# A change to a kernel

A Trainium2 kernel in raw Bass. Each change is traced through the code before it is run; then its result is given, and at the end why.

## The inputs

From the reference program:

~~~python
D_MODEL = 1024
BATCH = 1
SEQ = 256
DEPTH = 1
D_MIX = 2 * D_MODEL
ATTN_WIDTH = D_MIX // 2
SB_HEAD_DIM = 64
SB_HEADS = ATTN_WIDTH // SB_HEAD_DIM
SB_BLOCK = 128
SSD_WIDTH = D_MIX - ATTN_WIDTH
SSD_HEAD_DIM = 64
SSD_HEADS = SSD_WIDTH // SSD_HEAD_DIM
SSD_GROUPS = 2
SSD_STATE = 128
SSD_CONV_K = 4
SSD_CHUNK = 128
SSD_CONV_CH = SSD_WIDTH + 2 * SSD_GROUPS * SSD_STATE
IN_SPLITS = (ATTN_WIDTH, ATTN_WIDTH, ATTN_WIDTH, SSD_WIDTH, SSD_WIDTH,
             SSD_GROUPS * SSD_STATE, SSD_GROUPS * SSD_STATE, SSD_HEADS)
D_IN = sum(IN_SPLITS)
MEM_LEN = 256
XA_HEADS = 4
XA_HEAD_DIM = D_MODEL // XA_HEADS
D_FF = 2816
EPS = 1e-6
ATTN_HEADS = 8
ATTN_KV_HEADS = 2
ATTN_GROUP = ATTN_HEADS // ATTN_KV_HEADS
ATTN_HEAD_DIM = 64
ATTN_WIDTH_2 = ATTN_HEADS * ATTN_HEAD_DIM
KV_WIDTH = ATTN_KV_HEADS * ATTN_HEAD_DIM
WINDOW = 128
ATTN_BLOCK = 128
HGRN_HEADS = 4
HGRN_DK = 128
HGRN_DV = 128
HGRN_WIDTH = HGRN_HEADS * HGRN_DK
HGRN_V_WIDTH = HGRN_HEADS * HGRN_DV
def setup_inputs(seed=0):
    out = dict(first_inputs(seed))
    for name, value in second_inputs(seed + 1).items():
        if name != "x":
            out[name + "_2"] = value
    return out
def setup_inputs(seed=0):
    import zlib
    import numpy as np
    out = dict(_drawn_inputs(seed))
    spreads = {}
    factors = {'ffn1_pre_g': 2.783,
     'ffn1_post_g': 3.715,
     'conv_b': 3.043,
     'ssd_norm_g': 3.923,
     'attn_norm_g': 4.078,
     'mix_post_g': 3.105,
     'xa_pre_g': 3.593,
     'xa_post_g': 3.559,
     'ffn2_pre_g': 4.792,
     'ffn2_post_g': 16.88,
     'norm_mix_g_2': 5.718,
     'attn_sinks_2': 109.515,
     'hgrn_lb_logits_2': 8.0,
     'hgrn_norm_g_2': 8.0,
     'norm_ffn_g_2': 31.904,
     'norm_final_g_2': 23.091}
    for name, (base, spread) in spreads.items():
        noise = np.random.default_rng([zlib.crc32(name.encode()), seed]).standard_normal(out[name].shape)
        drawn = base * np.exp(spread * noise) if base else spread * noise
        out[name] = __import__('jax').numpy.asarray(drawn.astype(out[name].dtype))
    for name, factor in factors.items():
        out[name] = (out[name] * factor).astype(out[name].dtype)
    return out
~~~

## The kernel

This version passes the check below. Parts that the changes do not touch are left out, as marked.

~~~python
import collections
import math
from contextlib import ExitStack
import concourse.bass as bass
from concourse import mybir
F32 = mybir.dt.float32
U32 = mybir.dt.uint32
I32 = mybir.dt.int32
F32R = mybir.dt.float32r
ALU = mybir.AluOpType
ACT = mybir.ActivationFunctionType
AX = mybir.AxisListType
P = 128
D = 1024
T = 256
EPS = 1e-6
NRAW = 4
# ... lines 18 to 29 left out
        self.engine, self.own, self.n, self.met, self.named = engine, own, 0, {}, {}
    def wait_ge(self, sem, value):
        if self.met.get(sem, 0) < value:
            self.met[sem] = value
            self.engine.wait_ge(sem, value)
    def mark(self, name=""):
        self.n += 1
        self.named.setdefault(name, []).append(self.n)
        return 1
    def nth(self, name, k):
        return self.named[name][k - 1] if k > 0 else 0
# ... lines 41 to 43 left out
def weight_plan(A):
# ... lines 45 to 63 left out
    first["mem"] = len(plan)
    plan.append(A["mem"][0].rearrange("(h p) d -> p h d", p=P))
# ... lines 66 to 90 left out
def body(nc, ctx, A, out):
    S = Signals(nc, ctx)
# ... lines 93 to 95 left out
    def sb(name, shape, dt=F32):
        return ctx.enter_context(nc.sbuf_tensor(name, shape, dt))
# ... lines 98 to 107 left out
    RAW = sb("RAW", [P, NRAW, 2048])
    with ExitStack() as early:
        YY, XH, XL = [early.enter_context(nc.sbuf_tensor(n, [P, k, T], F32R)) for n, k in (("YY", 32), ("XH", 8), ("XL", 8))]
# ... lines 111 to 113 left out
    bank = [ps[:, i, :] for i in range(8)]
    pair = [ps[:, 2 * i:2 * i + 2, :].rearrange("p a b -> p (a b)") for i in range(4)]
    xn_ps = (pair[3], pair[0])
    NT = (XH[:, :, :], XL[:, :, :])
# ... lines 118 to 133 left out
    def heads(v, n):
        return v.rearrange("p (h d) -> p h d", h=n)
    col, n_rows1 = {}, 0
    GAINS = (("ffn1_pre_g", 8), ("mix_pre_g", 8), ("xa_pre_g", 8), ("mem_g", 8), ("ffn2_pre_g", 8),
             ("norm_mix_g_2", 8), ("norm_ffn_g_2", 8), ("attn_norm_g", 8), ("ssd_norm_g", 8), ("conv_b", 12),
             ("hgrn_norm_g_2", 1))
    for name, n in GAINS:
        col[name] = n_rows1
        n_rows1 += n
    for i in range(4):
        col["conv_w%d" % i] = 112 + 12 * i
    def pg(name, c):
        return PG[:, col[name] + c:col[name] + c + 1]
    ROWS = ("ffn1_post_g", "mix_post_g", "xa_post_g", "ffn2_post_g", "norm_ffn_g_2", "norm_final_g_2")
    dtb, alog, dsk, sink = sm(16), sm(16), sm(16), sm(8)
    ssq, rs, msq, half_c, eps_c = sm(2), sm(2), sm(2), sm(16), sm(1)
    ssm, msm, rsm = sm(2), sm(2), sm(2)
    dt, adt, na, dtmp = two(sm(32)), two(sm(32)), sm(16), two(sm(32))
    wdec, eacs = sm(16), sm(16)
    ss2, ms2, rs2 = sm(4), sm(4), sm(4)
    scr = [[sm(8) for _ in range(4)] for _ in range(2)]
    assert smallat[0] <= 512
    sqb = small[:, 256:512]
    sg = [ar(256 * i, 256) for i in range(4)]
    sgu = [ar(1024 + 256 * i, 256) for i in range(4)]
# ... lines 159 to 164 stand in the diff
    V = Y = XN
    ee = [ar(12298 + 384 * i, 384) for i in range(2)]
    sp_ = [ar(13066 + 384 * i, 384) for i in range(2)]
    at_ = [ar(13834 + 384 * i, 384) for i in range(2)]
    kTm = [four(GB[:, 0, :]), ar(6144, 4, 256)]
    Vm = [ar(7168, 2, 512), ar(2048, 2, 512)]
    M0 = RAW[:, first["mem"] % NRAW, :].rearrange("p (h d) -> p h d", h=2)
    cb = ar(13322, 4, P)
    Mb = [ar(2048 + 512 * i, 4, P) for i in range(2)]
    xw, st = ar(0, D), ar(1024, D)
    Lb = [ar(3072 + 512 * i, 4, P) for i in range(2)]
    Gb = [ar(12298 + 512 * i, 4, P) for i in range(2)]
    tmp = ar(13834, 512)
    qTm = ar(8192, 8, 256)
    Sx = [ar(10240 + 1024 * i, 4, 256) for i in range(2)]
    pT = ar(12288, 8, 256)
    oT = catB
    bias = ar(10752, 8, 256)
    di = AR[:, 12800:13056].bitcast(I32)
    df, ng = ar(13056, 256), ar(13312, 256)
    aq, ak, av = ar(0, 4, 256), ar(1024, 256), ar(1280, 2, 128)
    hq, kn, lf, hv, hg = ar(1536, 4, 256), ar(2560, 2, 512), ar(3584, 2, 512), ar(4608, 2, 512), ar(5632, 4, 256)
    eb, kinv, kd, aT = ar(6656, 4, 256), ar(7680, 4, 256), ar(8704, 2, 512), ar(9728, 2, 4, P)
    ga, gh = ar(10752, 8, 256), ar(2560, 8, 256)
    ST = ar(12800, 2, 4, P)
    S0, S1 = ar(6656, 8, 128), ar(7680, 8, 256)
    pT2 = ar(9728, 8, 3, P)
    ya, yh = (YY[:, 0:4, :], YY[:, 4:8, :]), (YY[:, 8:12, :], YY[:, 12:16, :])
# ... lines 193 to 218 left out
    NORM = {n: i for i, n in enumerate(("ffn1_pre", "ffn1_post", "mix_pre", "mem", "ssd", "ssd1", "mix_post", "xa_pre",
# ... lines 220 to 222 left out
    TURN = {"ffn1": 0, "mix": 1, "mem": 2, "xa": 3, "ffn2": 4, "mix2": 5, "peer": 6}
    ACC = {"ffn1": 0, "w_out": 11, "wo": 19, "ffn2": 23}
    ACC_END = {"ffn1": 11, "mix": 19, "xa": 23, "ffn2": 34}
    MEM = first["mem"]
# ... lines 227 to 230 left out
    WBUF += [tuple(YY[:, a:a + 8, :].rearrange("p a b -> p (a b)") for a in (b, b + 8)) for b in (16, 0)]
# ... lines 232 to 239 left out
    at_bank = {}
# ... lines 241 to 281 left out
    def pe_program():
# ... lines 283 to 290 left out
        ball, b47, b03, b45 = ring(*range(8)), ring(4, 5, 6, 7), ring(0, 1, 2, 3), ring(4, 5)
        zb, yb, b67 = ring(0, 1, 2, 3), ring(6, 7), ring(6, 7)
        def mm(out_, lhsT, rhs, start, stop=True):
            return nc.tensor.matmul(out_, lhsT, rhs, start=start, stop=stop, skip_group_check=True)
        def mm3(out_, w, x, start, stop):
            mm(out_, w[0], x[0], start, False)
            mm(out_, w[0], x[1], False, False)
            return mm(out_, w[1], x[0], False, stop)
        def mm3x(out_, w, x, start, stop):
            mm(out_, x[0], w[0], start, False)
            mm(out_, x[1], w[0], False, False)
            return mm(out_, x[0], w[1], False, stop)
# ... lines 303 to 312 left out
        def xtok(x, c, half):
            return [v[:, c, half * 128:half * 128 + 128] for v in x]
# ... lines 315 to 321 left out
        def nat2(i, w, nt, done, n):
            for half in range(2):
                for c in range(8):
                    pe.wait_ge(S["turned"], 4 * nt + c // 2 + 1)
                    ins = mm3x(bank[i][:, half * 256:half * 256 + 256], wcols(w, c, 0, 256), xtok(NT, c, half),
# ... lines 327 to 336 left out
        def accumulate(name, jp, total, x, at, ready, n):
# ... lines 338 to 343 left out
            for half in range(2):
                for jj in range(2):
                    for nb in range(2):
                        ins = mm3x(bank[2 * half + nb], wcols(w, jj, nb * 512, 512), xtok(x, at + jj, half),
                                   jp == 0 and jj == 0, jp == total - 1 and jj == 1)
                ins.then_inc(pe.own, pe.mark("acc"))
        def turn(src, name, ready, n, banks):
            q = TURN[name]
            for pr in range(4):
                i = at_bank["turn", q, pr] = banks()
                pe.wait_ge(*freed[i])
                pe.wait_ge(S[ready], n)
                pe.wait_ge(S["const"], 6)
                for cc in range(2):
                    for half in range(2):
                        c = 2 * pr + cc
                        ins = nc.tensor.transpose(bank[i][:, cc * 256 + half * 128:cc * 256 + half * 128 + 128],
                                                  src[:, half, c * 128:(c + 1) * 128], ident)
                ins.then_inc(pe.own, pe.mark("tr"))
                freed[i] = (S["turned"], 4 * q + pr + 1)
        def ffn(name, nt):
            f = 0 if name == "ffn1" else 1
            def down(i):
                v = YY[:, 4 * (i % 3):4 * (i % 3) + 4, :]
                accumulate(name, i, NFF, (v[:, 0:2, :], v[:, 2:4, :]), 0, "gsplit", 22 * f + 2 * i + 2)
            for i in range(NFF):
                bb = [b47(), b47()]
# ... lines 371 to 395 left out
        turn(XN, "ffn1", "xn", 2 * PRE["ffn1"] + 2, ball)
        ffn("ffn1", TURN["ffn1"])
        nt = TURN["mix"]
        turn(XN, "mix", "xn", 2 * PRE["mix"] + 2, ball)
# ... lines 400 to 405 left out
        def at_sum(j):
# ... lines 407 to 410 left out
            mm(bank[7][:, 0:256], ones, sqb, j == 0, j == 7).then_inc(pe.own, pe.mark("att_sum"))
            freed[7] = (S["rb_sqrt"], 1)
        def at_values(h):
# ... lines 414 to 418 left out
            mm(bank[6][o:o + 64, 0:256], V[:, 0, 64 * h:64 * h + 64], at_[i][:, 0:256], True)
            mm(bank[6][o:o + 64, 128:256], V[:, 1, 64 * h:64 * h + 64], at_[i][:, 256:384], False).then_inc(pe.own, pe.mark("att_pv"))
            if i:
                freed[6] = (S["att_sq"], h // 2 + 1)
        def at_logs(h):
            z = bank[at_bank["att", h]]
            pe.wait_ge(S["sp_masked"], h + 1)
            mm(z[:, 0:256], negtri, sp_[h % 2][:, 0:256], False)
            mm(z[:, 128:256], negones, sp_[h % 2][:, 256:384], False)
            mm(z[:, 256:384], negtri, sp_[h % 2][:, 256:384], False).then_inc(pe.own, pe.mark("att_log"))
            freed[at_bank["att", h]] = (S["a_exp"], h + 1)
        def at_scores(h):
            i = at_bank["att", h] = zb()
            o = 64 * (h % 2)
            pe.wait_ge(*freed[i])
            pe.wait_ge(S["q_out"], 4)
            pe.wait_ge(S["k_out"], 4)
            mm(bank[i][:, 0:256], kT[o:o + 64, h // 2, 0:128], qT[o:o + 64, h // 2, :], True)
            mm(bank[i][:, 256:384], kT[o:o + 64, h // 2, 128:256], qT[o:o + 64, h // 2, 128:256],
               False).then_inc(pe.own, pe.mark("att_z"))
        def attend(i):
            if 0 <= i - 3 < 8:
                at_sum(i - 3)
            for h in (2 * i - 4, 2 * i - 3):
                if 0 <= h < 16:
                    at_values(h)
            for h in (2 * i - 2, 2 * i - 1):
                if 0 <= h < 16:
                    at_logs(h)
            for h in (2 * i, 2 * i + 1):
                if h < 16:
                    at_scores(h)
        for j in product(nat2, 4, nt, b45, "win", 12, lambda j: (S["z_out"], j + 1)):
            attend(j)
        for j in product(tile2, 6, nt, b45, "win", 16, lambda j: (S["x_out"], 2 * j + 2)):
# ... lines 454 to 466 stand in the diff
        def kv(n, banks):
            for _ in product(tile2 if n < 4 else nat2, 1, TURN["mem"], banks, "kv_mm", n, lambda j: (S["kv_out"], n + 1)):
                pass
        attend(10)
# ... lines 471 to 477 stand in the diff
                for r in range(2):
                    ins = nc.tensor.transpose(bank[i][:, half * 256 + r * 128:half * 256 + r * 128 + 128],
                                              xc[:, 2 * q + r, half * 128:half * 128 + 128], ident)
            ins.then_inc(pe.own, pe.mark("xt"))
            freed[i] = (S["xt_out"], q + 1)
        i = at_bank["xt", 4] = b47()
        pe.wait_ge(*freed[i])
        for g in range(2):
            ins = nc.tensor.transpose(bank[i][:, g * 128:g * 128 + 128], xc[:, 8 + g, 0:128], ident)
        ins.then_inc(pe.own, pe.mark("xt"))
        freed[i] = (S["xt_out"], 5)
        i = at_bank["da"] = b47()
        pe.wait_ge(*freed[i])
        pe.wait_ge(S["dt"], 1)
        mm(bank[i][:, 0:16], tri_le, adt[:, 1, :], True)
        mm(bank[i][:, 16:32], tri_gt, adt[:, 0, :], False).then_inc(pe.own, pe.mark("da_mm"))
        freed[i] = (S["da"], 1)
        i = at_bank["cb"] = b47()
        pe.wait_ge(*freed[i])
        for c in range(2):
            for g in range(2):
                ins = mm(bank[i][:, (2 * c + g) * 128:(2 * c + g) * 128 + 128], xc[:, 8 + g, c * 128:c * 128 + 128],
                         xc[:, 10 + g, c * 128:c * 128 + 128], True)
        ins.then_inc(pe.own, pe.mark("cb_mm"))
        freed[i] = (S["cb"], 1)
        accumulate("w_out", 0, 8, catA, 0, "catA", 2)
        for g in range(2):
            i = at_bank["st", g] = b47()
# ... lines 506 to 508 left out
            mm(bank[i], bn[:, g * 128:g * 128 + 128], xw[:, g * 512:g * 512 + 512], True).then_inc(pe.own, pe.mark("st_mm"))
            freed[i] = (S["st"], g + 1)
        def decays(n):
            i = at_bank["dec", n] = b45()
            pe.wait_ge(S["mb"], n + 1)
            pe.wait_ge(*freed[i])
            for r in range(4):
                ins = mm(bank[i][:, r * 128:r * 128 + 128], Mb[n % 2][:, r, :], tri_le, True)
            ins.then_inc(pe.own, pe.mark("dec_mm"))
            freed[i] = (S["dec"], n + 1)
        def within(n):
# ... lines 520 to 526 left out
            for r in range(4):
                h = 8 * g + 4 * hq_ + r
                ins = mm(bank[i][:, (h % 8) * 64:(h % 8) * 64 + 64], Gb[n % 2][:, r, :], xn[:, c, h * 64:h * 64 + 64], True)
            ins.then_inc(pe.own, pe.mark("y_mm"))
            freed[i] = (S["y_add"], n // 2 + 1)
        def carried(i):
# ... lines 533 to 535 left out
            b = at_bank["off", g] = b45()
            pe.wait_ge(*freed[b])
            pe.wait_ge(S["st"], g + 1)
            mm(bank[b], xc[:, 10 + g, 128:256], st[:, g * 512:g * 512 + 512], True).then_inc(pe.own, pe.mark("off_mm"))
            freed[b] = (S["off"], g + 1)
        def turn_y(i):
            c, g = i // 2, i % 2
            b = at_bank["yt", i] = b45()
# ... lines 544 to 551 left out
        for n in range(8):
            if n < 7:
                decays(n + 1)
            if n % 2:
                kv(2 + n // 2, b45)
# ... lines 557 to 570 left out
        kv(6, b47)
        kv(7, b47)
        turn(XN, "xa", "xn", 2 * PRE["xa"] + 2, b47)
        for _ in product(tile2, 4, TURN["xa"], ball, "xq_mm", 0, lambda j: (S["xq"], j + 1)):
            pass
        for half in range(2):
            for hp in range(2):
# ... lines 578 to 581 left out
                for r in range(2):
                    h = 2 * hp + r
                    for d in range(2):
                        ins = mm(bank[i][:, r * 256:r * 256 + 256], qTm[:, 2 * h + d, half * 128:half * 128 + 128],
# ... lines 586 to 588 left out
        for h in range(4):
# ... lines 590 to 602 left out
            for d in range(2):
                for m in range(2):
                    ins = mm(bank[i][:, d * 256:d * 256 + 256],
# ... lines 606 to 613 left out
        turn(XN, "ffn2", "xn", 2 * PRE["ffn2"] + 2, ball)
        ffn("ffn2", TURN["ffn2"])
        nt = TURN["mix2"]
        turn(XN, "mix2", "xn", 2 * PRE["mix2"] + 2, ball)
# ... lines 618 to 624 left out
        for half in range(2):
            for c in range(8):
                ins = mm3x(bank[i][:, 256 + half * 128:384 + half * 128], wcols(w, c, 128, 128), xtok(NT, c, half),
# ... lines 628 to 640 left out
        for h in range(8):
# ... lines 642 to 646 left out
            mm(bank[i][:, 0:128], aq[o:o + 64, j, 0:128], ak[o:o + 64, 0:128], True)
            mm(bank[i][:, 128:384], aq[o:o + 64, j, 128:256], ak[o:o + 64, 0:256], False).then_inc(pe.own, pe.mark("s_mm"))
# ... lines 649 to 667 left out
        for jp in range(2):
# ... lines 669 to 672 left out
            for r in range(2):
                for q in range(2):
                    h = 2 * (2 * jp + r) + q
                    o, g, c0 = 64 * q, h // 4, r * 256
                    mm(bank[i][o:o + 64, c0:c0 + 128], av[:, 0, g * 64:g * 64 + 64], pT2[:, h, 2, :], r == 0)
                    mm(bank[i][o:o + 64, c0 + 128:c0 + 256], av[:, 0, g * 64:g * 64 + 64], pT2[:, h, 0, :], False)
                    ins = mm(bank[i][o:o + 64, c0 + 128:c0 + 256], av[:, 1, g * 64:g * 64 + 64], pT2[:, h, 1, :], False)
            ins.then_inc(pe.own, pe.mark("ya_mm"))
            freed[i] = (S["ya"], jp + 1)
        for jp in range(2):
# ... lines 683 to 685 left out
            for r in range(2):
                h = 2 * jp + r
                for half in range(2):
                    ins = mm(bank[i][:, r * 256 + half * 128:r * 256 + half * 128 + 128],
# ... lines 690 to 702 left out
        for half in range(2):
            i = at_bank["g", half] = ball()
            pe.wait_ge(*freed[i])
            mm(bank[i], bt_gt, lf[:, half, :], True).then_inc(pe.own, pe.mark("g_mm"))
            freed[i] = (S["kd_e"], half + 1)
        def additions(c):
# ... lines 709 to 712 left out
            for h in range(4):
                ins = mm(bank[c % 4][:, h * 128:h * 128 + 128], kd[r:r + 32, half, h * 128:h * 128 + 128],
# ... lines 715 to 717 left out
        def across(c):
            pe.wait_ge(S["state"], c)
            for h in range(4):
                c0 = (h % 2) * 256 + 32 * c
                ins = mm(bank[4 + h // 2][:, c0:c0 + 32], ST[:, (c - 1) % 2, h, :], hq[:, h, 32 * c:32 * c + 32], False)
# ... lines 723 to 725 left out
        for half in range(2):
# ... lines 727 to 729 left out
            for h in range(4):
                ins = mm(bank[half][:, h * 128:h * 128 + 128], kinv[:, h, half * 128:half * 128 + 128],
# ... lines 732 to 738 left out
        for h in range(4):
            for half in range(2):
                c0 = (h % 2) * 256 + half * 128
                mm(bank[4 + h // 2][:, c0:c0 + 128], hv[:, half, h * 128:h * 128 + 128], aT[:, half, h, :], c0 == 0)
# ... lines 743 to 751 left out
        for jp in range(2):
            pe.wait_ge(*freed[2 + jp])
            pe.wait_ge(S["ob_sq"], jp + 1)
            mm(bank[2 + jp], ones, JA[:, 512 * jp:512 * jp + 512], True).then_inc(pe.own, pe.mark("ob_sum"))
# ... lines 756 to 775 left out
        def add_h(half):
            pe.wait_ge(S["post"], 2 * POST["ffn2"] + 2)
            for nb in range(2):
                pe.wait_ge(*freed[2 * half + nb])
                mm(bank[2 * half + nb], ident, H[:, half, nb * 512:nb * 512 + 512], True, False)
        def out_half(half, jp, end):
            w = operand(W2[jp], 2)
            for jj in range(2):
                for nb in range(2):
                    ins = mm3x(bank[2 * half + nb], wcols(w, jj, nb * 512, 512), xtok(NT, 2 * jp + jj, half),
                               False, end and jj == 1)
            ins.then_inc(pe.own, pe.mark("out%d" % half))
        def turn_half(half):
            for q in range(2):
                i = at_bank["turn_half", half, q] = b45()
# ... lines 791 to 810 left out
        def scores(i, halves, banks):
# ... lines 812 to 815 left out
            for half in halves:
                for r in range(2):
                    c0 = half * 256 + r * 128
                    ins = mm(bank[b][:, c0:c0 + 128], qp[:, 2 * (i % 2) + r, half * 128:half * 128 + 128],
# ... lines 820 to 822 left out
        def first_query(i, half, w, banks):
            b = at_bank["pq", i, half] = banks()
            pe.wait_ge(*freed[b])
            for r in range(2):
                for c in range(8):
                    pe.wait_ge(S["turned"], 4 * TURN["peer"] + 2 * half + c // 4 + 1)
                    ins = mm3(bank[b][:, r * 128:r * 128 + 128], wcols(w, c, r * 128, 128), xtok(NT, c, half),
# ... lines 830 to 860 left out
        def item(j):
# ... lines 862 to 873 left out
            for nb in range(2):
                ins = mm(bank[4 + 2 * half + nb], diag[nd % 8], spots[s][:, nb * 512:nb * 512 + 512], lead,
# ... lines 876 to 896 left out
    def act_program():
        cursor = [0]
        def hi():
            k = DVE_HI.stop if cursor[0] in DVE_HI else cursor[0]
            cursor[0] = k + 1
            n = load_of(k)
            v, kt = raw_view(n)
            act.wait_ge(S["raw%d" % (n % NRAW)], raw_at[n])
            if before_in_buf(k) is not None:
                act.wait_ge(pe.own, pe.nth(*gone[before_in_buf(k)]))
            nc.scalar.activation(conv(0, k, kt), v, ACT.Copy).then_inc(act.own, act.mark("hi"))
        def square(name, half, src, to, sem, n, junk=JA):
# ... lines 909 to 919 left out
        def turn(name, gain):
            q = TURN[name]
            for pr in range(4):
                b = bank[at_bank["turn", q, pr]]
                act.wait_ge(pe.own, pe.nth("tr", 4 * q + pr + 1))
                act.wait_ge(S["pg"], 1)
                for cc in range(2):
                    c = 2 * pr + cc
                    ins = nc.scalar.activation(XH[:, c, :], b[:, cc * 256:cc * 256 + 256], ACT.Copy,
                                               scale=pg(gain, c) if gain else 1.0)
                ins.then_inc(act.own, act.mark("tr_hi"))
        def ffn(f):
            for i in range(NFF):
# ... lines 933 to 935 left out
                hi()
                hi()
                for r in range(2):
# ... lines 939 to 943 left out
                    act.wait_ge(S["gated"], J + 1)
                    if i >= 3:
                        act.wait_ge(pe.own, pe.nth("acc", 2 * (ACC["ffn2" if f else "ffn1"] + i - 3) + 2))
                    nc.scalar.activation(YY[:, 4 * (i % 3) + r, :], sgu[j % 4], ACT.Copy).then_inc(act.own, act.mark("ghi"))
                if i:
                    hi()
            hi()
        nc.scalar.dma_start(H[:, 1, :], A["x"][0, P:2 * P, :]).then_inc(S["x1"], 16)
        square("ffn1_pre", 0, H[:, 0, :], ssq[:, 0:1], S["x0"], 16)
        square("ffn1_pre", 1, H[:, 1, :], ssq[:, 1:2], S["x1"], 16)
        hi()
        turn("ffn1", "ffn1_pre_g")
        for v, name, n in ((dtb, "dt_bias", 16), (alog, "a_log", 16), (dsk, "d_skip", 16), (sink, "attn_sinks_2", 8)):
            nc.scalar.dma_start(v, A[name][0].unsqueeze(0).broadcast_to([P, n])).then_inc(S["head_rows"], 16)
        nc.scalar.dma_start(LB[:, :, :], A["hgrn_lb_logits_2"].unsqueeze(0).broadcast_to([P, 2, 512])).then_inc(S["head_rows"], 16)
        ffn(0)
        postnorm("ffn1")
        prenorm("mix", 2 * POST["ffn1"] + 1)
        nc.scalar.dma_start(wdt, A["w_in"][0].rearrange("(c p) n -> p c n", p=P)[:, :, 5632:5648]).then_inc(S["wdt"], 16)
        turn("mix", "mix_pre_g")
        for j in range(4):
            hi()
            act.wait_ge(pe.own, pe.nth("win", j + 1))
            nc.scalar.activation(qT[:, 2 * j:2 * j + 2, :], two(bank[at_bank["win", j]]), ACT.Copy,
# ... lines 968 to 973 stand in the diff
                    act.wait_ge(pe.own, pe.nth("att_pv", h + 1))
                    nc.scalar.activation(qT[:, h // 2, :], bank[6][:, 0:256], ACT.Copy)
                    act.wait_ge(pe.own, pe.nth("att_sum", h // 2))
                    nc.scalar.activation(sqb, bank[6][:, 0:256], ACT.Square).then_inc(S["att_sq"], 1)
            for h in (2 * i - 2, 2 * i - 1):
                if 0 <= h < 16:
                    act.wait_ge(pe.own, pe.nth("att_log", h + 1))
                    act.wait_ge(pe.own, pe.nth("att_pv", h - 1))
                    nc.scalar.activation(at_[h % 2], bank[at_bank["att", h]][:, 0:384], ACT.Exp).then_inc(S["a_exp"], 1)
            if i >= 8:
                return
            ns = []
            for h in (2 * i, 2 * i + 1):
                e = ee[h % 2]
                act.wait_ge(pe.own, pe.nth("att_z", h + 1))
                act.wait_ge(S["sp_pos"], h - 1)
                nc.scalar.activation(e, bank[at_bank["att", h]][:, 0:384], ACT.Abs).then_inc(act.own, act.mark())
                act.wait_ge(act.own, act.n)
                nc.scalar.activation(e, e, ACT.Exp, scale=-1.0).then_inc(act.own, act.mark())
                ns.append(act.n)
            for h, n in zip((2 * i, 2 * i + 1), ns):
                act.wait_ge(act.own, n)
                nc.scalar.activation(ee[h % 2], ee[h % 2], ACT.Ln, bias=1.0).then_inc(act.own, act.mark("att_ln"))
        for j in range(4):
            act.wait_ge(pe.own, pe.nth("win", 12 + j + 1))
            nc.scalar.activation(Z[:, :, 256 * j:256 * j + 256], two(bank[at_bank["win", 12 + j]]),
                                 ACT.Copy).then_inc(S["z_out"], 1)
            attend(j)
        act.wait_ge(S["pad"], 1)
        for j in range(6):
            for r in range(2):
                c = 2 * j + r
                act.wait_ge(pe.own, pe.nth("win", 16 + j + 1))
                act.wait_ge(S["conv"], c - 2)
                nc.scalar.activation(xraw[c % 3][:, 3:259], bank[at_bank["win", 16 + j]][:, r * 256:r * 256 + 256],
                                     ACT.Copy).then_inc(S["x_out"], 1)
            attend(4 + j)
        for half in range(2):
# ... lines 1012 to 1032 stand in the diff
        nc.scalar.activation(xc[:, 0:8, :], xc[:, 0:8, :], ACT.Silu).then_inc(S["x_silu"], 1)
        act.wait_ge(pe.own, pe.nth("att_sum", 8))
        act.wait_ge(S["const"], 15)
        nc.scalar.activation(sqb, bank[7][:, 0:256], ACT.Sqrt, scale=1.0 / D, bias=eps_c).then_inc(S["rb_sqrt"], 1)
        hi()
        kv(1)
        for q in range(4):
            act.wait_ge(pe.own, pe.nth("xt", q + 1))
            nc.scalar.activation(xn[:, :, q * 256:q * 256 + 256], two(bank[at_bank["xt", q]]), ACT.Copy).then_inc(S["xt_out"], 1)
        act.wait_ge(pe.own, pe.nth("xt", 5))
        nc.scalar.activation(bn, bank[at_bank["xt", 4]][:, 0:256], ACT.Copy).then_inc(S["xt_out"], 1)
        act.wait_ge(pe.own, pe.nth("da_mm", 1))
        nc.scalar.activation(eacs, bank[at_bank["da"]][:, 0:16], ACT.Exp)
        nc.scalar.activation(wdec, bank[at_bank["da"]][:, 16:32], ACT.Exp).then_inc(S["da"], 1)
        for j in range(8):
            act.wait_ge(S["an"], j + 1)
            nc.scalar.activation(catA[0][:, j, :], qT[:, j, :], ACT.Copy).then_inc(act.own, act.mark("an_hi"))
        hi()
        for g in range(2):
            act.wait_ge(pe.own, pe.nth("st_mm", g + 1))
            nc.scalar.activation(st[:, g * 512:g * 512 + 512], bank[at_bank["st", g]], ACT.Copy).then_inc(S["st"], 1)
        def decays(n):
            act.wait_ge(pe.own, pe.nth("dec_mm", n + 1))
            act.wait_ge(S["gb"], n - 1)
            nc.scalar.activation(Lb[n % 2], four(bank[at_bank["dec", n]]), ACT.Exp).then_inc(S["dec"], 1)
# ... lines 1058 to 1060 left out
        def turn_y(i):
            c, g = i // 2, i % 2
            act.wait_ge(pe.own, pe.nth("yt", i + 1))
            for r in range(4):
                j = 4 * g + r
                ins = nc.scalar.activation(catB[0][:, j, c * 128:c * 128 + 128],
                                           bank[at_bank["yt", i]][:, r * 128:r * 128 + 128], ACT.Copy,
# ... lines 1068 to 1072 left out
        for n in range(8):
            if n < 7:
                decays(n + 1)
            if n:
                hi()
# ... lines 1078 to 1084 left out
        hi()
        turn_y(3)
        for _ in range(3):
            hi()
        postnorm("mix")
        hi()
        prenorm("xa", 2 * POST["mix"] + 1)
        kv(6)
        hi()
        kv(7)
        turn("xa", "xa_pre_g")
        for j in range(4):
            hi()
            act.wait_ge(pe.own, pe.nth("xq_mm", j + 1))
            nc.scalar.activation(qTm[:, 2 * j:2 * j + 2, :], two(bank[at_bank["xq_mm", j]]), ACT.Copy,
                                 scale=0.0625).then_inc(S["xq"], 1)
        for half in range(2):
# ... lines 1102 to 1107 left out
        for h in range(4):
            if h % 2:
                act.wait_ge(pe.own, pe.nth("pt", h + 1))
                nc.scalar.activation(pT[:, 2 * h:2 * h + 2, :], two(bank[at_bank["pt", h]]), ACT.Copy).then_inc(S["pT_a"], 1)
            act.wait_ge(pe.own, pe.nth("xo", h + 1))
            nc.scalar.activation(oT[0][:, 2 * h:2 * h + 2, :], two(bank[at_bank["xo", h]]), ACT.Copy).then_inc(act.own, act.mark("o_hi"))
        for _ in range(4):
            hi()
        postnorm("xa")
        prenorm("ffn2", 2 * POST["xa"] + 1)
        turn("ffn2", "ffn2_pre_g")
# ... lines 1119 to 1121 left out
        turn("mix2", "norm_mix_g_2")
        nc.scalar.dma_start(keys, A["peer_keys_2"][0].rearrange("a h n d -> n (a h) d")).then_inc(S["keys"], 16)
        for jp in range(2):
            hi()
            act.wait_ge(pe.own, pe.nth("win2", jp + 1))
            nc.scalar.activation(aq[:, 2 * jp:2 * jp + 2, :], two(bank[at_bank["win2", jp]]), ACT.Copy,
                                 scale=0.125).then_inc(S["aq"], 1)
        def turn_keys(q):
            act.wait_ge(pe.own, pe.nth("key_t", q + 1))
            nc.scalar.activation(keys[:, 4 * q:4 * q + 4, :], four(bank[at_bank["key_t", q]]), ACT.Copy).then_inc(S["keysT"], 1)
        hi()
        act.wait_ge(pe.own, pe.nth("win2", 3))
        nc.scalar.activation(ak, bank[at_bank["win2", 2]][:, 0:256], ACT.Copy)
        nc.scalar.activation(av, two(bank[at_bank["win2", 2]][:, 256:512]), ACT.Copy).then_inc(S["akv"], 1)
        hi()
        for q in range(4):
            turn_keys(q)
        for j in range(2):
            hi()
# ... lines 1141 to 1143 left out
        for j in range(2):
            hi()
            act.wait_ge(pe.own, pe.nth("win2", 6 + j))
            nc.scalar.activation(hv[:, :, 256 * j:256 * j + 256], two(bank[at_bank["win2", 5 + j]]),
                                 ACT.Copy).then_inc(S["hv"], 1)
# ... lines 1149 to 1155 left out
        for j in range(4):
            dst = hq if j < 2 else hg
            if j < 3:
                hi()
# ... lines 1160 to 1167 left out
        for h in range(1, 8, 2):
            act.wait_ge(pe.own, pe.nth("p_t", h + 1))
            nc.scalar.activation(pT2[:, h, :, :], bank[at_bank["p_t", h]][:, 0:384].rearrange("p (a b) -> p a b", a=3),
                                 ACT.Copy).then_inc(S["pT2_a"], 1)
        for jp in range(2):
            act.wait_ge(pe.own, pe.nth("ya_mm", jp + 1))
            nc.scalar.activation(ya[0][:, 2 * jp:2 * jp + 2, :], two(bank[at_bank["ya", jp]]), ACT.Copy).then_inc(act.own, act.mark("ya_hi"))
# ... lines 1175 to 1180 left out
        for half in range(2):
            act.wait_ge(pe.own, pe.nth("g_mm", half + 1))
            nc.scalar.activation(kd[:, half, :], bank[at_bank["g", half]], ACT.Exp).then_inc(S["kd_e"], 1)
        for j in range(8):
            hi()
            if j == 6:
                hi()
# ... lines 1188 to 1196 left out
        hi()
# ... lines 1198 to 1204 left out
        for jp in range(2):
            act.wait_ge(S["yh_f"], jp + 1)
            nc.scalar.activation(yh[0][:, 2 * jp:2 * jp + 2, :], rb[jp], ACT.Copy).then_inc(act.own, act.mark("yh_hi"))
            hi()
        for p in range(4):
            if p:
                hi()
            act.wait_ge(S["mg"], p + 1)
            nc.scalar.activation(XH[:, 2 * p:2 * p + 2, :], mt[p % 2], ACT.Copy).then_inc(act.own, act.mark("mg_hi"))
        def turn_half(half):
            for q in range(2):
                act.wait_ge(pe.own, pe.nth("tr_half", 2 * half + q + 1))
                nc.scalar.activation(XH[:, 4 * q:4 * q + 4, half * 128:half * 128 + 128],
                                     four(bank[at_bank["turn_half", half, q]]), ACT.Copy).then_inc(act.own, act.mark("tr_half"))
        def first_query(i, half):
            act.wait_ge(pe.own, pe.nth("pq_mm", SCORED[i, half]))
            nc.scalar.activation(qp[:, 2 * i:2 * i + 2, half * 128:half * 128 + 128],
                                 two(bank[at_bank["pq", i, half]][:, 0:256]), ACT.Copy).then_inc(S["pq"], 1)
        def first_scores(i, half):
            act.wait_ge(pe.own, pe.nth("psc_mm", SCORED[i, half]))
            nc.scalar.activation(SC[half][:, 2 * i:2 * i + 2, :],
                                 two(bank[at_bank["psc", i, half]][:, half * 256:half * 256 + 256]),
                                 ACT.Copy).then_inc(S["psc"], 1)
        def second_norm(half):
            n = pe.nth("out%d" % half, 4)
            square("peer", half, pair[half], ssq[:, half:half + 1], pe.own, n, xn2[half])
            nc.scalar.activation(H[:, half, :], pair[half], ACT.Copy).then_inc(S["h2"], 1)
        second_norm(0)
        hi()
        turn_half(0)
        hi()
        def xn_out(half):
            act.wait_ge(*(S["psc"], 10) if half else (S["mg"], 2))
            act.wait_ge(S["xn"], 2 * PRE["peer"] + half + 1)
            nc.scalar.activation(xn_ps[half], xn2[half], ACT.Copy).then_inc(act.own, act.mark("xn_out"))
        xn_out(0)
        def query():
# ... lines 1242 to 1248 left out
            for i in range(2):
                first_query(i, 1)
                hi()
                first_scores(i, 1)
        def evict(i):
# ... lines 1254 to 1256 left out
            nc.scalar.activation(qp[:, a:a + 2, :], two(bank[at_bank["pq", i, 0]]), ACT.Copy).then_inc(S["pq"], 1)
            if i + 2 < 8:
                hi()
        def keep(i):
            act.wait_ge(pe.own, pe.nth("psc_mm", SCORED[i, 0]))
            b = bank[at_bank["psc", i, 0]]
            nc.scalar.activation(SC[0][:, 2 * i:2 * i + 2, :], two(b[:, 0:256]), ACT.Copy)
            nc.scalar.activation(SC[1][:, 2 * i:2 * i + 2, :], two(b[:, 256:512]), ACT.Copy).then_inc(S["psc"], 1)
        def gates(n):
            x = un[n % 3]
            act.wait_ge(S["best"], n + 1)
            nc.scalar.activation(x["nb"], x["best"][:, 0:1], ACT.Copy, scale=-1.0).then_inc(act.own, act.mark())
# ... lines 1269 to 1272 left out
        def item(j):
            n, kk = j // 16, j % 16
            if on_pe(j):
# ... lines 1276 to 1279 left out
                nc.scalar.activation(diag[nd % 8], ident, ACT.Copy, scale=un[m % 3]["w"][:, mk:mk + 1]).then_inc(S["diag"], 1)
# ... lines 1281 to 1301 left out
    def dve_program():
        cursor = [0]
        def lo():
            k = cursor[0]
            cursor[0] += 1
            n = load_of(k)
            v, kt = raw_view(n)
            if k in DVE_HI:
                dve.wait_ge(S["raw%d" % (n % NRAW)], raw_at[n])
                dve.wait_ge(pe.own, pe.nth(*gone[before_in_buf(k)]))
                nc.vector.tensor_copy(conv(0, k, kt), v).then_inc(dve.own, dve.mark())
                dve.wait_ge(dve.own, dve.n)
            else:
                dve.wait_ge(act.own, act.nth("hi", k + 1 - (len(DVE_HI) if k >= DVE_HI.stop else 0)))
            nc.vector.tensor_tensor(conv(1, k, kt), v, conv(0, k, kt).bitcast(F32), ALU.subtract).then_inc(S["lo"], 1)
        def mean_sq(name, half, ms, ss, n, coef=1.0):
# ... lines 1318 to 1335 left out
        def turn(name, gain):
            q = TURN[name]
            for pr in range(4):
                b = bank[at_bank["turn", q, pr]]
                dve.wait_ge(act.own, act.nth("tr_hi", 4 * q + pr + 1))
                for cc in range(2):
                    c = 2 * pr + cc
                    h_, src = XH[:, c, :].bitcast(F32), b[:, cc * 256:cc * 256 + 256]
                    if gain:
                        ins = nc.vector.scalar_tensor_tensor(out=XL[:, c, :], in0=src, scalar=pg(gain, c), in1=h_,
                                                             op0=ALU.mult, op1=ALU.subtract)
                    else:
                        ins = nc.vector.tensor_tensor(XL[:, c, :], src, h_, ALU.subtract)
                ins.then_inc(S["turned"], 1)
        def ffn(f):
            for i in range(NFF):
# ... lines 1352 to 1355 left out
                for r in range(2):
# ... lines 1357 to 1364 left out
                    nc.vector.tensor_tensor(YY[:, a + 2, :], sgu[j % 4], YY[:, a, :].bitcast(F32),
                                            ALU.subtract).then_inc(S["gsplit"], 1)
# ... lines 1367 to 1369 left out
        def forget_bound():
# ... lines 1371 to 1373 left out
            nc.vector.tensor_tensor(lt[:, 0:2, :], LB[:, :, :], lt[:, 2, :].unsqueeze(1).broadcast_to([P, 2, 512]),
                                    ALU.subtract).then_inc(S["lb_max"], 1)
            dve.wait_ge(act.own, act.nth("lb_exp", 1))
            nc.vector.tensor_tensor(lt[:, 1, :], lt[:, 0, :], lt[:, 1, :], ALU.add).then_inc(dve.own, dve.mark())
            dve.wait_ge(dve.own, dve.n)
            nc.vector.reciprocal(lt[:, 1, :], lt[:, 1, :]).then_inc(dve.own, dve.mark())
            dve.wait_ge(dve.own, dve.n)
            nc.vector.tensor_tensor(LB[:, 0, :], lt[:, 0, :], lt[:, 1, :], ALU.mult).then_inc(dve.own, dve.mark())
            dve.wait_ge(dve.own, dve.n)
            nc.vector.tensor_scalar(LB[:, 1, :], LB[:, 0, :], -1.0, 1.0, ALU.mult, ALU.add).then_inc(S["lb"], 1)
        dve.wait_ge(pe.own, pe.nth("gain_t", 1))
        nc.vector.tensor_copy(PG[:, 0:n_rows1], bank[0][:, 0:n_rows1])
        nc.vector.tensor_copy(PG[:, 112:160], bank[0][:, 112:160]).then_inc(S["pg"], 1)
        prenorm("ffn1")
        lo()
        dve.wait_ge(S["pg"], 1)
        turn("ffn1", "ffn1_pre_g")
        ffn(0)
        postnorm("ffn1", 0, 0.5)
        prenorm("mix")
        turn("mix", "mix_pre_g")
        for j in range(4):
            lo()
        for j in range(4):
            lo()
            dve.wait_ge(pe.own, pe.nth("win", 4 + j + 1))
            nc.vector.tensor_copy(kT[:, 2 * j:2 * j + 2, :], two(bank[at_bank["win", 4 + j]])).then_inc(S["k_out"], 1)
        for j in range(4):
# ... lines 1402 to 1407 stand in the diff
            for h in (2 * i, 2 * i + 1):
                dve.wait_ge(act.own, act.nth("att_ln", h + 1))
                dve.wait_ge(pe.own, pe.nth("att_log", h - 1))
                nc.vector.scalar_tensor_tensor(out=sp_[h % 2], in0=bank[at_bank["att", h]][:, 0:384], scalar=0.0,
                                               in1=ee[h % 2], op0=ALU.max, op1=ALU.add).then_inc(S["sp_pos"], 1)
        for j in range(4):
            lo()
            attend(j)
        for j in range(6):
            if j < 5:
                lo()
            for c in (2 * j, 2 * j + 1):
                x = xraw[c % 3]
                dve.wait_ge(S["x_out"], c + 1)
                nc.vector.tensor_scalar(xc[:, c, :], x[:, 0:256], pg("conv_w0", c), pg("conv_b", c), ALU.mult,
                                        ALU.add).then_inc(dve.own, dve.mark())
                for q in (1, 2):
                    dve.wait_ge(dve.own, dve.n)
                    nc.vector.scalar_tensor_tensor(out=xc[:, c, :], in0=x[:, q:q + 256], scalar=pg("conv_w%d" % q, c),
                                                   in1=xc[:, c, :], op0=ALU.mult, op1=ALU.add).then_inc(dve.own, dve.mark())
                dve.wait_ge(dve.own, dve.n)
                nc.vector.scalar_tensor_tensor(out=xc[:, c, :], in0=x[:, 3:259], scalar=pg("conv_w3", c),
                                               in1=xc[:, c, :], op0=ALU.mult, op1=ALU.add).then_inc(S["conv"], 1)
            attend(4 + j)
        for half in range(2):
# ... lines 1433 to 1442 stand in the diff
        dve.wait_ge(dve.own, dve.n)
        nc.vector.tensor_copy(dt, adt).then_inc(dve.own, dve.mark())
        dve.wait_ge(dve.own, dve.n)
# ... lines 1446 to 1454 stand in the diff
        dve.wait_ge(S["da"], 1)
        nc.vector.tensor_tensor(wdec, wdec, dt[:, 0, :], ALU.mult).then_inc(dve.own, dve.mark("wdec"))
        dve.wait_ge(pe.own, pe.nth("cb_mm", 1))
        nc.vector.tensor_tensor(cb, four(bank[at_bank["cb"]]), tri_le.unsqueeze(1).broadcast_to([P, 4, P]),
                                ALU.mult).then_inc(S["cb"], 1)
        dve.wait_ge(S["rbc"], 1)
        for js in (range(0, 2), range(2, 8)):
            for j in js:
                nc.vector.scalar_tensor_tensor(out=qT[:, j, :], in0=qT[:, j, :], scalar=pg("attn_norm_g", j), in1=sqb,
                                               op0=ALU.mult, op1=ALU.mult).then_inc(S["an"], 1)
            for j in js:
                dve.wait_ge(act.own, act.nth("an_hi", j + 1))
                nc.vector.tensor_tensor(catA[1][:, j, :], qT[:, j, :], catA[0][:, j, :].bitcast(F32),
                                        ALU.subtract).then_inc(S["catA"], 1)
        def masked(n):
            c, h0 = n // 4, 8 * ((n // 2) % 2) + 4 * (n % 2)
            dve.wait_ge(pe.own, pe.nth("dec_mm", n - 1))
            for r in range(4):
                ins = nc.vector.tensor_scalar(Mb[n % 2][:, r, :], tri_gt, adt[:, c, h0 + r:h0 + r + 1], None, ALU.mult)
            ins.then_inc(S["mb"], 1)
        def within(n):
            c, g, h0 = n // 4, (n // 2) % 2, 8 * ((n // 2) % 2) + 4 * (n % 2)
            dve.wait_ge(S["dec"], n + 1)
            dve.wait_ge(S["cb"], 1)
            dve.wait_ge(pe.own, pe.nth("y_mm", n - 1))
# ... lines 1480 to 1502 left out
        def turn_y(i):
# ... lines 1504 to 1508 left out
            for r in range(4):
                j = 4 * g + r
                ins = nc.vector.scalar_tensor_tensor(
                    out=catB[1][:, j, c * 128:c * 128 + 128], in0=bank[at_bank["yt", i]][:, r * 128:r * 128 + 128],
                    scalar=pg("ssd_norm_g", j), in1=catB[0][:, j, c * 128:c * 128 + 128].bitcast(F32),
                    op0=ALU.mult, op1=ALU.subtract)
# ... lines 1515 to 1536 left out
        turn("xa", "xa_pre_g")
        for j in range(4):
            lo()
        for half in range(2):
# ... lines 1541 to 1547 left out
        for half in range(2):
# ... lines 1549 to 1555 left out
        for h in range(4):
# ... lines 1557 to 1560 left out
            nc.vector.tensor_tensor(oT[1][:, 2 * h:2 * h + 2, :], two(bank[at_bank["xo", h]]),
                                    oT[0][:, 2 * h:2 * h + 2, :].bitcast(F32), ALU.subtract).then_inc(S["o_lo"], 1)
# ... lines 1563 to 1566 left out
        turn("ffn2", "ffn2_pre_g")
# ... lines 1568 to 1575 left out
        turn("mix2", "norm_mix_g_2")
# ... lines 1577 to 1595 left out
        def row_max(half):
# ... lines 1597 to 1603 left out
            nc.vector.tensor_tensor(es, sink, mx, ALU.subtract)
# ... lines 1605 to 1634 left out
        for jp in range(2):
            dve.wait_ge(act.own, act.nth("ya_hi", jp + 1))
            nc.vector.tensor_tensor(ya[1][:, 2 * jp:2 * jp + 2, :], two(bank[at_bank["ya", jp]]),
                                    ya[0][:, 2 * jp:2 * jp + 2, :].bitcast(F32), ALU.subtract).then_inc(S["ya"], 1)
# ... lines 1639 to 1645 left out
        for half in range(2):
# ... lines 1647 to 1669 left out
        for jp in range(2):
# ... lines 1671 to 1679 left out
            nc.vector.tensor_tensor(yh[1][:, 2 * jp:2 * jp + 2, :], rb[jp], yh[0][:, 2 * jp:2 * jp + 2, :].bitcast(F32),
                                    ALU.subtract).then_inc(S["yh"], 1)
# ... lines 1682 to 1693 left out
        def merged_lo(p):
            g = slice(2 * p, 2 * p + 2)
            dve.wait_ge(act.own, act.nth("mg_hi", p + 1))
            nc.vector.tensor_tensor(XL[:, g, :], mt[p % 2], XH[:, g, :].bitcast(F32), ALU.subtract).then_inc(S["merged"], 1)
# ... lines 1698 to 1709 left out
        def turn_half(half):
            for q in range(2):
                o = slice(half * 128, half * 128 + 128)
                dve.wait_ge(act.own, act.nth("tr_half", 2 * half + q + 1))
                nc.vector.tensor_tensor(XL[:, 4 * q:4 * q + 4, o], four(bank[at_bank["turn_half", half, q]]),
                                        XH[:, 4 * q:4 * q + 4, o].bitcast(F32), ALU.subtract).then_inc(S["turned"], 1)
# ... lines 1716 to 1839 left out
    def pool_program():
# ... lines 1841 to 1886 left out
        for half in range(2):
            rstd("mem", half, rsm[:, half:half + 1], msm[:, half:half + 1])
# ... lines 1889 to 1921 left out
        for half in range(2):
# ... lines 1923 to 1949 left out
    def sp_program():
        nc.sync.dma_start(H[:, 0, :], A["x"][0, 0:P, :]).then_inc(S["x0"], 16)
        def load(n):
            s, src = n % NRAW, plan[n]
            if n == MEM + NRAW:
                sp.wait_ge(S["turned"], 4 * TURN["mem"] + 4)
# ... lines 1956 to 2000 left out
_INS = ['x', 'mem', 'ffn1_pre_g', 'ffn1_w_gu', 'ffn1_w_down', 'ffn1_post_g', 'mix_pre_g', 'w_in', 'conv_w',
        'conv_b', 'dt_bias', 'a_log', 'd_skip', 'ssd_norm_g', 'attn_norm_g', 'w_out', 'mix_post_g', 'xa_pre_g',
        'mem_g', 'xa_wq', 'xa_wkv', 'xa_wo', 'xa_post_g', 'ffn2_pre_g', 'ffn2_w_gu', 'ffn2_w_down', 'ffn2_post_g',
# ... lines 2004 to 2022 left out
~~~

## The check

Each version is built for the chip and then run in the instruction-level simulator with its race detector on. The run must end, and the outputs must be finite and agree with the reference within bounds. A version can fail by a data race, a semaphore race, a deadlock, NaN or inf, wrong values, a read of memory that it has not written, or a refusal by the build. The simulator fills memory that was never written with NaN and refuses most reads of bytes that still belong to an earlier tile.

## Change 1, to the kernel above

~~~diff
--- before.py
+++ after.py
@@ -159,6 +159,7 @@
     lt = ar(4096, 3, 512)
     qT, kT, Z = ar(0, 8, 256), ar(2048, 8, 256), ar(4096, 2, D)
     wdt = ar(11264, 8, 16)
+    wdt_ = [YY[:, 31, 128 * i:128 * i + 128].rearrange("p (c n) -> p c n", c=8) for i in range(2)]
     catA, catB = (YY[:, 0:8, :], YY[:, 8:16, :]), (YY[:, 16:24, :], YY[:, 24:32, :])
     xc, xn, bn = ar(6144, 12, 256), ar(9216, 2, D), ar(11264, 256)
     xraw = [ar(11520 + 259 * i, 259) for i in range(3)]
@@ -454,13 +455,11 @@
             attend(4 + j)
         i = at_bank["dt"] = b45()
         pe.wait_ge(*freed[i])
-        pe.wait_ge(S["wdt"], 16)
+        pe.wait_ge(S["wdt"], 17)
         for half in range(2):
             for c in range(8):
-                for q in range(2):
-                    ins = mm(bank[i][:, half * 16:half * 16 + 16],
-                             NT[q][:, c, half * 128:half * 128 + 128].bitcast(F32), wdt[:, c, :],
-                             c == 0 and q == 0, c == 7 and q == 1)
+                ins = mm3x(bank[i][:, half * 16:half * 16 + 16], (wdt_[0][:, c, :], wdt_[1][:, c, :]), xtok(NT, c, half),
+                           c == 0, c == 7)
         ins.then_inc(pe.own, pe.mark("dt_mm"))
         freed[i] = (S["dt_in"], 1)
         turn(M0, "mem", "mn", 2, b45)
@@ -471,7 +470,7 @@
         kv(0, b45)
         kv(1, b45)
         for q in range(4):
-            i = at_bank["xt", q] = b47()
+            i = at_bank["xt", q] = zb()
             pe.wait_ge(*freed[i])
             pe.wait_ge(S["x_silu"], 2)
             for half in range(2):
@@ -968,6 +967,8 @@
                                  scale=0.125).then_inc(S["q_out"], 1)
         for j in range(8):
             hi()
+        act.wait_ge(S["wdt"], 16)
+        nc.scalar.activation(wdt_[0], wdt, ACT.Copy).then_inc(act.own, act.mark("wdt_hi"))
         def attend(i):
             for h in (2 * i - 4, 2 * i - 3):
                 if 0 <= h < 16 and h % 2:
@@ -1012,21 +1013,21 @@
             square("mem", half, M0[:, half, :], ssm[:, half:half + 1], S["raw%d" % (MEM % NRAW)], raw_at[MEM])
         act.wait_ge(S["head_rows"], 80)
         nc.scalar.activation(na, alog, ACT.Exp).then_inc(act.own, act.mark("na"))
+        hi()
+        turn("mem", "mem_g")
+        hi()
         act.wait_ge(S["dt_in"], 1)
         nc.scalar.activation(dtmp, dt, ACT.Abs).then_inc(act.own, act.mark())
         act.wait_ge(act.own, act.n)
         nc.scalar.activation(dtmp, dtmp, ACT.Exp, scale=-1.0).then_inc(act.own, act.mark())
         act.wait_ge(act.own, act.n)
         nc.scalar.activation(dtmp, dtmp, ACT.Ln, bias=1.0).then_inc(act.own, act.mark("dt_ln"))
-        turn("mem", "mem_g")
         def kv(n):
             dst, a = (kTm if n < 4 else Vm)[(n // 2) % 2], n % 2
             o = dst[:, 2 * a:2 * a + 2, :] if n < 4 else dst[:, :, 256 * a:256 * a + 256]
             act.wait_ge(pe.own, pe.nth("kv_mm", n + 1))
             act.wait_ge(S["post_g"], 2 * POST["ffn1"] + 2)
             nc.scalar.activation(o, two(bank[at_bank["kv_mm", n]]), ACT.Copy).then_inc(S["kv_out"], 1)
-        hi()
-        hi()
         kv(0)
         act.wait_ge(S["conv"], 12)
         nc.scalar.activation(xc[:, 8:12, :], xc[:, 8:12, :], ACT.Silu).then_inc(S["x_silu"], 1)
@@ -1402,6 +1403,8 @@
             lo()
             dve.wait_ge(pe.own, pe.nth("win", 8 + j + 1))
             nc.vector.tensor_copy(V[:, :, 256 * j:256 * j + 256], two(bank[at_bank["win", 8 + j]])).then_inc(S["v_out"], 1)
+        dve.wait_ge(act.own, act.nth("wdt_hi", 1))
+        nc.vector.tensor_tensor(wdt_[1], wdt, wdt_[0].bitcast(F32), ALU.subtract).then_inc(S["wdt"], 1)
         def attend(i):
             if i >= 8:
                 return
@@ -1433,10 +1436,13 @@
             mean_sq("mem", half, msm[:, half:half + 1], ssm[:, half:half + 1], D)
             dve.wait_ge(S["rstd"], 2 * NORM["mem"] + half + 1)
             nc.vector.tensor_scalar(M0[:, half, :], M0[:, half, :], rsm[:, half:half + 1], None, ALU.mult).then_inc(S["mn"], 1)
+        lo()
+        turn("mem", "mem_g")
         dve.wait_ge(pe.own, pe.nth("dt_mm", 1))
         dve.wait_ge(S["head_rows"], 80)
         nc.vector.tensor_tensor(dt, two(bank[at_bank["dt"]][:, 0:32]), dtb.unsqueeze(1).broadcast_to([P, 2, 16]),
                                 ALU.add).then_inc(S["dt_in"], 1)
+        lo()
         dve.wait_ge(act.own, act.nth("dt_ln", 1))
         nc.vector.scalar_tensor_tensor(out=adt, in0=dt, scalar=0.0, in1=dtmp, op0=ALU.max,
                                        op1=ALU.add).then_inc(dve.own, dve.mark())
@@ -1446,9 +1452,6 @@
         dve.wait_ge(act.own, act.nth("na", 1))
         nc.vector.scalar_tensor_tensor(out=adt, in0=dt, scalar=-1.0, in1=na.unsqueeze(1).broadcast_to([P, 2, 16]),
                                        op0=ALU.mult, op1=ALU.mult).then_inc(S["dt"], 1)
-        turn("mem", "mem_g")
-        lo()
-        lo()
         dve.wait_ge(S["rb_sqrt"], 1)
         nc.vector.reciprocal(sqb, sqb).then_inc(S["rbc"], 1)
         lo()
~~~

### Trace

1. The diff in order, no judgement.
   - Names: `wdt_`, two F32R views of `YY[:, 31, ...]`, columns 0-127 and 128-255, each shaped [P, 8, 16].
   - PE dt: the wait on `S["wdt"]` goes from 16 to 17. The bitcast F32 products become `mm3x` on the split pair.
   - PE xt: banks for q = 0..3 come from `zb` (0-3) instead of `b47` (4-7).
   - ACT: after eight `hi()`, a wait for 16 and a copy of `wdt` into `wdt_[0]`, marked `wdt_hi`.
   - ACT: `hi()`, `turn("mem")` and `hi()` move in front of the `dt_in` wait.
   - DVE: after the V copies, `wdt_[1] = wdt - wdt_[0]`, incrementing `S["wdt"]` by 1.
   - DVE: `lo()` and `turn("mem")` move in front of the add that increments `dt_in`. A second `lo()` goes between that add and the `dt_ln` wait.
   - DVE: the old `turn` and two `lo()` after `S["dt"]` go away.

2. Shapes and space. `YY` is [P, 32, 256] in F32R, so row 31 holds 256 elements and two 128-element halves fit exactly; 8 × 16 = 128. No new allocation is made. Could another owner of row 31 be live? `catB[1]` is `YY[:, 24:32]`, first written by `turn_y`, well after dt. The `ffn` gate buffers use rows 0-11. `WBUF` also has a pair whose second half is rows 24-31; which weight pieces use it is set in lines left out, so this stays unsettled.

3. The split. ACT waits `S["wdt"]` at 16, the full DMA increment, which the Trainium skill's DMA page gives as the point at which all data has landed. DVE waits `wdt_hi` before reading both `wdt` and `wdt_[0]`. Could DVE's +1 complete the 16 early? It comes only after ACT has passed 16, so the count runs 16 and then 17. PE's 17 therefore covers both halves. An ACT copy and a DVE subtract, all in SBUF, are legal operands.

4. The dt products. `mm3x(out, w, x)` issues `x[0]·w[0]`, `x[1]·w[0]` and `x[0]·w[1]`: a [128, 128] stationary operand and a [128, 16] moving one, output 16 columns. Half 0 writes columns 0-15 and half 1 writes 16-31. The `start` of half 1 clears the bits of the bank, as the skill's PSUM page describes. Half 0 is complete by then, and the clear leaves data alone. The dropped low×low term is the one that every other `mm3x` drops. The arithmetic closes.

5. The xt banks. `zb` was called 16 times by `at_scores`, so it stands at bank 0 again and q = 0..3 take 0..3. Their `freed` entries are `a_exp` at 13 to 16, from ACT's `attend`, which precede this. The `b47` ring loses four calls of a four-bank ring, so later users keep their banks. `accumulate("w_out", 0, ...)` then writes banks 0-3. Does it follow the xt evictions? It takes `"catA", 2`, which needs `an_hi`, and ACT issues those copies after all xt copies; its `freed` waits are in lines left out. No fault appears here on the printed lines.

6. The moved `turn("mem")`, PE side. PE issues:
   `i = at_bank["dt"] = b45()` ... `ins.then_inc(pe.own, pe.mark("dt_mm"))`, `freed[i] = (S["dt_in"], 1)`, `turn(M0, "mem", "mn", 2, b45)`.
   `b45` is `ring(4, 5)`. Say dt takes bank 4 (the case of 5 mirrors it). In `turn`, pr 0 takes 5, pr 1 takes 4, pr 2 takes 5 and pr 3 takes 4. Each does `pe.wait_ge(*freed[i])` before its transposes. For pr 0, `freed[5]` is the last x product's `x_out`, which ACT increments earlier. For pr 1, `freed[4]` is `(S["dt_in"], 1)`. So the second pair of transposes cannot start until `dt_in` reaches 1.

7. Who increments `dt_in`? The printed increment is DVE's add: `nc.vector.tensor_tensor(dt, two(bank[at_bank["dt"]][:, 0:32]), ...).then_inc(S["dt_in"], 1)`. After the change, DVE's order is `mean_sq` and `mn` for two halves, `lo()`, `turn("mem", "mem_g")`, wait `dt_mm`, add. Does DVE's `turn` need PE's pr 1? With q = 2 it runs pr 0..3 and for each does `dve.wait_ge(act.own, act.nth("tr_hi", 4 * q + pr + 1))`. At pr 1 that is the 10th `tr_hi`. ACT's `turn` marks that only after `act.wait_ge(pe.own, pe.nth("tr", 4 * q + pr + 1))`, the 10th `tr`. PE's 10th `tr` is the pr 1 pair of step 6.

8. Running the values:
   - PE finishes dt and does pr 0 on bank 5 (`tr` 9).
   - ACT does `tr_hi` 9.
   - DVE subtracts, and `turned` reaches 9.
   - PE stops at `dt_in` >= 1, with the counter at 0.
   - ACT stops at `tr` 10.
   - DVE stops at `tr_hi` 10.
   - DVE's add, which would raise `dt_in`, is behind that stop on the same in-order queue.

   Could the `met` memo skip PE's wait? `dt_in` was never waited on by PE before. Could another ring position spare it? With two banks and four pairs in rotation, the dt bank returns at pr 1 whichever it is. In the removed order DVE made the add first and then turned, which released pr 1; the new order loses exactly that.

9. The other moved calls. ACT's second `hi()` and its `dt_in` wait stand behind its stalled `turn`, so ACT cannot help. Pool and SP have no printed increment of `dt_in`, and its threshold of 1 was met by DVE's single add. The cycle DVE → ACT → PE → DVE is closed.

10. Weighing. The split of `wdt`, the 17 count and the xt banks hold on the printed lines. Row 31 against an extra weight buffer is only a possibility resting on unseen lines. The wait cycle over the dt bank is certain on every schedule and stops the mem transposes after the first pair. The forecast is a deadlock: PE waits for `dt_in`, DVE for `tr_hi` 10, and ACT for `tr` 10.

Verdict before the run: it deadlocks (chance of passing: 3 in 100).

### Result

The version deadlocked.

~~~text
DeadlockException: Deadlock detected!
simulate(): machine quiescent with 56 timeline(s) still parked — deadlock:
  core 0 I-10738: parked on SemWait { wait: SyncWait { sync_type: semaphore, id: 101, ant_name: Some("scalar"), wait_mode: sem_ge_imm, wait_value: Some(160), wait_reg: None }, receive_overhead_ns: 7 }
  core 0 I-12999: parked on SemWait { wait: SyncWait { sync_type: semaphore, id: 102, ant_name: Some("vector"), wait_mode: sem_ge_imm, wait_value: Some(60), wait_reg: None }, receive_overhead_ns: 8 }
  core 0 I-15233: parked on SemWait { wait: SyncWait { sync_type: semaphore, id: 107, ant_name: Some("turned"), wait_mode: sem_ge_imm, wait_value: Some(12), wait_reg: None }, receive_overhead_ns: 0 }
[cut]
~~~

## Trying a fix

Step 8 of the trace already found this fault. The wait for "scalar" 160 is likely DVE's for `tr_hi` 10; "turned" 12 matches SP's printed wait before load `MEM + NRAW`; the owner of "vector" 60 is not shown, as the message is cut. The repair can raise `dt_in` before DVE's `turn`.

~~~diff
--- before.py
+++ after.py
@@ -1437,10 +1437,10 @@
             dve.wait_ge(S["rstd"], 2 * NORM["mem"] + half + 1)
             nc.vector.tensor_scalar(M0[:, half, :], M0[:, half, :], rsm[:, half:half + 1], None, ALU.mult).then_inc(S["mn"], 1)
-        lo()
-        turn("mem", "mem_g")
         dve.wait_ge(pe.own, pe.nth("dt_mm", 1))
         dve.wait_ge(S["head_rows"], 80)
         nc.vector.tensor_tensor(dt, two(bank[at_bank["dt"]][:, 0:32]), dtb.unsqueeze(1).broadcast_to([P, 2, 16]),
                                 ALU.add).then_inc(S["dt_in"], 1)
+        lo()
+        turn("mem", "mem_g")
         lo()
         dve.wait_ge(act.own, act.nth("dt_ln", 1))
~~~

The add needs only `dt_mm` and `head_rows`, so `dt_in` reaches 1 and PE's second transpose pair can start. ACT keeps `hi`, `turn`, `hi`, and DVE matches it with `lo`, `turn`, `lo`, so no count or space changes. The remaining risks are an owner of `YY` row 31 in left-out lines and the xt banks, neither of which the stopped run fully exercised. They weigh less than the closed cycle. Chance of passing: 84 in 100.

The patched version passed the check.

The pass confirms that the wait cycle is gone and that no second fault lay behind it in the simulator; the patched version was not run on a chip. The patch cures the fault and adds no wait. It gives up one part of the change, DVE's first `lo()` and `turn("mem", "mem_g")` ahead of the dt add, and keeps ACT's new order. PE's choice of bank for the dt products is another place to mend. Tying `scalar` 160 to `tr_hi` 10 rests partly on left-out counts.

## Why change 1 failed

Each queue executes its waits in program order. So an increment that frees a PSUM bank must not stand behind a wait whose own producer needs that bank. This rule comes from the code.

In the kernel before change 1, DVE did the add before the turn, and that order protected the two-bank ring.

The same semaphores would hang a chip (not run). The Trainium skill's page on debugging hangs lists an unsatisfiable set of semaphore waits as a cause.

The trace in hindsight. The forecast was right, and by the real cause. Steps 6 and 7 decided it, and both hold. Step 2 left row 31 against an extra weight buffer open. The patched version keeps that row and passes, which settles it for the simulator only. Step 5 (`freed` waits of `accumulate`) and step 9 (Pool and SP) leaned on left-out lines. The deadlock bears out step 9, and the patched version, which keeps the xt banks, bears out step 5 in the simulator.

To carry over. When an evacuation that frees a PSUM bank is moved behind another consumer on the same engine, walk the bank ring: if that consumer's producer must reuse the bank, the two wait on each other.
